# MLA probability transposes: new PSUM placement, relaxed waits before the transposes, and a reordered step list

A Trainium2 kernel in raw Bass, reviewed for correctness before it was run.

## The reference

~~~python
import jax, jax.numpy as jnp
from jax import lax
import numpy as np
D_MODEL = 2048
BATCH = 1
SEQ = 512
DEPTH = 1
CHUNK = 64
WINDOW = 128
WINDOW_CHUNKS = WINDOW // CHUNK
ROPE_THETA = 10000.0
EPS = 1e-6
Q_BLOCK = 128
MASK_VALUE = -1e30
A_HEADS = 16
A_KV_HEADS = 2
A_HEAD_DIM = 64
A_WIDTH = A_HEADS * A_HEAD_DIM
B_HEADS = 8
B_Q_LORA = 512
B_KV_LORA = 256
B_NOPE = 128
B_ROPE = 64
B_V = 128
B_WIDTH = B_HEADS * B_V
MIX_WIDTH = A_WIDTH + B_WIDTH
A_Q_COLS = A_WIDTH
A_K_COLS = A_KV_HEADS * A_HEAD_DIM
A_V_COLS = A_KV_HEADS * A_HEAD_DIM
A_G_COLS = A_WIDTH
B_CQ_COLS = B_Q_LORA
B_CKV_COLS = B_KV_LORA
B_KR_COLS = B_ROPE
B_G_COLS = B_WIDTH
IN_COLS = A_Q_COLS + A_K_COLS + A_V_COLS + A_G_COLS + B_CQ_COLS + B_CKV_COLS + B_KR_COLS + B_G_COLS
kernel_name = "hybrid_swa_sink_mla_gated_block"
def rms_norm(x, w):
    xf = x.astype(jnp.float32)
    y = xf * lax.rsqrt(jnp.mean(xf * xf, axis=-1, keepdims=True) + EPS)
    return (y * w.astype(jnp.float32)).astype(x.dtype)
def rope_tables(positions, dim):
    inv_freq = 1.0 / (ROPE_THETA ** (jnp.arange(0, dim, 2, dtype=jnp.float32) / dim))
    ang = positions.astype(jnp.float32)[:, None] * inv_freq[None, :]
    return jnp.cos(ang), jnp.sin(ang)
def apply_rope(t, cos, sin):
    half = t.shape[-1] // 2
    t1, t2 = t[..., :half], t[..., half:]
    c = cos[None, :, None, :].astype(t.dtype)
    s = sin[None, :, None, :].astype(t.dtype)
    return jnp.concatenate([t1 * c - t2 * s, t2 * c + t1 * s], axis=-1)
def split_columns(h):
    sizes = [A_Q_COLS, A_K_COLS, A_V_COLS, A_G_COLS, B_CQ_COLS, B_CKV_COLS, B_KR_COLS, B_G_COLS]
    offs = [int(o) for o in np.cumsum(sizes)[:-1]]
    return jnp.split(h, offs, axis=-1)
def swa_sink_attention(q, k, v, sinks):
    bsz, seq = q.shape[0], q.shape[1]
    n_chunks = seq // CHUNK
    groups = A_HEADS // A_KV_HEADS
    qc = q.reshape(bsz, n_chunks, CHUNK, A_KV_HEADS, groups, A_HEAD_DIM)
    def band(t):
        tc = t.reshape(bsz, n_chunks, CHUNK, A_KV_HEADS, A_HEAD_DIM)
        shifted = [jnp.pad(tc, ((0, 0), (j, 0), (0, 0), (0, 0), (0, 0)))[:, :n_chunks]
                   for j in range(WINDOW_CHUNKS - 1, -1, -1)]
        return jnp.concatenate(shifted, axis=2)
    kb, vb = band(k), band(v)
    scale = A_HEAD_DIM ** -0.5
    scores = jnp.einsum('bcqhgd,bckhd->bhgcqk', qc, kb).astype(jnp.float32) * scale
    chunk_idx = jnp.arange(n_chunks)[:, None]
    back = (WINDOW_CHUNKS - 1) - jnp.arange(WINDOW_CHUNKS * CHUNK)[None, :] // CHUNK
    valid = (chunk_idx - back) >= 0
    scores = jnp.where(valid[None, None, None, :, None, :], scores, MASK_VALUE)
    sink = jnp.broadcast_to(
        sinks.astype(jnp.float32).reshape(A_KV_HEADS, groups)[None, :, :, None, None, None],
        scores.shape[:-1] + (1,))
    probs = jax.nn.softmax(jnp.concatenate([scores, sink], axis=-1), axis=-1)[..., :-1]
    out = jnp.einsum('bhgcqk,bckhd->bcqhgd', probs.astype(v.dtype), vb)
    return out.reshape(bsz, seq, A_WIDTH)
def mla_attention(q_nope, q_rope, k_nope, k_rope, v):
    bsz, seq = q_nope.shape[0], q_nope.shape[1]
    n_blocks = seq // Q_BLOCK
    scale = (B_NOPE + B_ROPE) ** -0.5
    k_chunk = jnp.arange(seq) // CHUNK
    def to_blocks(t):
        return jnp.moveaxis(t.reshape((bsz, n_blocks, Q_BLOCK) + t.shape[2:]), 1, 0)
    def one_block(args):
        qn, qr, blk = args
        s = (jnp.einsum('bqhd,bkhd->bhqk', qn, k_nope)
             + jnp.einsum('bqhd,bkd->bhqk', qr, k_rope)).astype(jnp.float32) * scale
        q_chunk = (blk * Q_BLOCK + jnp.arange(Q_BLOCK)) // CHUNK
        allowed = k_chunk[None, :] <= q_chunk[:, None]
        s = jnp.where(allowed[None, None], s, MASK_VALUE)
        p = jax.nn.softmax(s, axis=-1)
        return jnp.einsum('bhqk,bkhd->bqhd', p.astype(v.dtype), v)
    out = lax.map(one_block, (to_blocks(q_nope), to_blocks(q_rope), jnp.arange(n_blocks)))
    out = jnp.moveaxis(out, 0, 1)
    return out.reshape(bsz, seq, B_WIDTH)
def setup_inputs(seed: int = 0) -> dict:
    key = jax.random.key(seed)
    ks = jax.random.split(key, 10)
    f32 = jnp.float32
    x = jax.random.normal(ks[0], (BATCH, SEQ, D_MODEL), f32)
    norm_in_w = 1.0 + 0.02 * jax.random.normal(ks[1], (D_MODEL,), f32)
    w_in = jax.random.normal(ks[2], (D_MODEL, IN_COLS), f32) * D_MODEL ** -0.5
    sinks_a = jax.random.normal(ks[3], (A_HEADS,), f32)
    q_a_norm_w = 1.0 + 0.02 * jax.random.normal(ks[4], (B_Q_LORA,), f32)
    w_q_b = jax.random.normal(ks[5], (B_Q_LORA, B_HEADS * (B_NOPE + B_ROPE)), f32) * B_Q_LORA ** -0.5
    kv_a_norm_w = 1.0 + 0.02 * jax.random.normal(ks[6], (B_KV_LORA,), f32)
    w_kv_b = jax.random.normal(ks[7], (B_KV_LORA, B_HEADS * (B_NOPE + B_V)), f32) * B_KV_LORA ** -0.5
    w_out = jax.random.normal(ks[8], (MIX_WIDTH, D_MODEL), f32) * MIX_WIDTH ** -0.5
    final_norm_w = 1.0 + 0.02 * jax.random.normal(ks[9], (D_MODEL,), f32)
    return {"x": x, "norm_in_w": norm_in_w, "w_in": w_in, "sinks_a": sinks_a,
            "q_a_norm_w": q_a_norm_w, "w_q_b": w_q_b, "kv_a_norm_w": kv_a_norm_w,
            "w_kv_b": w_kv_b, "w_out": w_out, "final_norm_w": final_norm_w}
def reference(x, norm_in_w, w_in, sinks_a, q_a_norm_w, w_q_b, kv_a_norm_w, w_kv_b, w_out, final_norm_w):
    bsz, seq = x.shape[0], x.shape[1]
    positions = jnp.arange(seq, dtype=jnp.int32)
    cos_a, sin_a = rope_tables(positions, A_HEAD_DIM)
    cos_b, sin_b = rope_tables(positions, B_ROPE)
    for _ in range(DEPTH):
        h = rms_norm(x, norm_in_w)
        proj = jnp.einsum('bsd,dc->bsc', h, w_in)
        a_q, a_k, a_v, a_g, b_cq, b_ckv, b_kr, b_g = split_columns(proj)
        qa = apply_rope(a_q.reshape(bsz, seq, A_HEADS, A_HEAD_DIM), cos_a, sin_a)
        ka = apply_rope(a_k.reshape(bsz, seq, A_KV_HEADS, A_HEAD_DIM), cos_a, sin_a)
        va = a_v.reshape(bsz, seq, A_KV_HEADS, A_HEAD_DIM)
        out_a = swa_sink_attention(qa, ka, va, sinks_a) * jax.nn.silu(a_g)
        qb = jnp.einsum('bsr,rc->bsc', rms_norm(b_cq, q_a_norm_w), w_q_b)
        qb = qb.reshape(bsz, seq, B_HEADS, B_NOPE + B_ROPE)
        qb_nope = qb[..., :B_NOPE]
        qb_rope = apply_rope(qb[..., B_NOPE:], cos_b, sin_b)
        kvb = jnp.einsum('bsr,rc->bsc', rms_norm(b_ckv, kv_a_norm_w), w_kv_b)
        kvb = kvb.reshape(bsz, seq, B_HEADS, B_NOPE + B_V)
        kb_nope, vb = kvb[..., :B_NOPE], kvb[..., B_NOPE:]
        kb_rope = apply_rope(b_kr[:, :, None, :], cos_b, sin_b)[:, :, 0, :]
        out_b = mla_attention(qb_nope, qb_rope, kb_nope, kb_rope, vb) * jax.nn.silu(b_g)
        mixed = jnp.concatenate([out_a, out_b], axis=-1)
        x = x + jnp.einsum('bsc,cd->bsd', mixed, w_out)
    return rms_norm(x, final_norm_w)
_drawn_inputs = setup_inputs
def setup_inputs(seed=0):
    import zlib
    import numpy as np
    out = dict(_drawn_inputs(seed))
    spreads = {}
    factors = {'norm_in_w': 8.0,
     'sinks_a': 8.0,
     'q_a_norm_w': 8.0,
     'kv_a_norm_w': 8.0,
     'final_norm_w': 2.786}
    for name, (base, spread) in spreads.items():
        noise = np.random.default_rng([zlib.crc32(name.encode()), seed]).standard_normal(out[name].shape)
        drawn = base * np.exp(spread * noise) if base else spread * noise
        out[name] = __import__('jax').numpy.asarray(drawn.astype(out[name].dtype))
    for name, factor in factors.items():
        out[name] = (out[name] * factor).astype(out[name].dtype)
    return out
~~~

## The kernel before

This version passed the check below.

Parts that the change does not touch are left out, as marked.

~~~python
from contextlib import ExitStack
import concourse.bass as bass
import numpy as np
from concourse import mybir
ALU = mybir.AluOpType
ACT = mybir.ActivationFunctionType
AX = mybir.AxisListType
F32 = mybir.dt.float32
F32R = mybir.dt.float32r
BF16 = mybir.dt.bfloat16
P = 128
D_MODEL, SEQ = 2048, 512
CHUNK = 64
EPS = 1e-6
MASK_VALUE = -1e30
A_HEADS, A_KV_HEADS, A_DIM = 16, 2, 64
B_HEADS, B_NOPE, B_ROPE, B_V = 8, 128, 64, 128
Q_LORA, KV_LORA = 512, 256
A_SCALE = A_DIM ** -0.5
B_SCALE = (B_NOPE + B_ROPE) ** -0.5
K_IN = D_MODEL // P
TOK = SEQ // P
A_TILES = A_HEADS * A_DIM // P
B_TILES = B_HEADS * B_V // P
MIX_TILES = A_TILES + B_TILES
CQ_T, CKV_T = Q_LORA // P, KV_LORA // P
CE = 1024
KV0 = 0
CQ0 = KV0 + 8
QA0 = CQ0 + 8
KR0 = QA0 + 16
GT0 = KR0 + 2
PB0 = GT0 + 32
WO0 = PB0 + 12
CHUNKS = WO0 + 32
RAW, HL = 2, 4
AHEAD = 3
T_CQ, T_QA, T_KR, T_GT = 4, 8, 16, 17
T_PB = T_GT + 16
PAIRS = B_HEADS // 2
PB_TILES = 7
A_QUADS, A_CHUNKS = 4, SEQ // CHUNK
AT_SCORES = [{4: 0, 7: 1, 9: 2, 12: 3}] + [{2: 0, 5: 1, 8: 2, 11: 3}] * 3
AT_TRANSPOSE = [{7: 0, 9: 1, 12: 2, 14: 3}] + [{5: 0, 8: 1, 11: 2, 14: 3}] * 3
AT_PV = [{9: 0, 11: 1, 14: 2, 16: 3}] + [{7: 0, 10: 1, 13: 2, 16: 3}] * 3
Q_SPLIT_AT, GATED_AT, LATENT_AT = 13, 1, 11
B_STEPS = ("S0 F S1 L F S2 T0 F S3 T1 F S4 T2 F S5 T3 F S6 F V0 T4 S7 F T5 F T6 F T7 F").split()
B_PIECES = [((0, (0, 1)),), ((1, (0, 1)),), ((2, (0, 1)),), ((3, (0, 1)),), ((4, (0, 1)),), ((4, (2, 3)),), ((5, (0, 1)),),
            ((5, (2, 3)),), ((6, (0, 1)),), ((6, (2, 3)),), ()]
CHUNK_OF_TILE = [(2, 2, 2, 2, 0, 1, 1)] + [(0, 0, 0, 0, 1, 2, 2)] * 3
TILE_ORDER = [(4, 5, 6, 0, 3, 1, 2)] + [(0, 1, 2, 3, 4, 5, 6)] * 3
TILE_POS = [{j: n for n, j in enumerate(order)} for order in TILE_ORDER]
SPLIT = [{j: n for n, j in enumerate(j for j in order if j != 4)} for order in TILE_ORDER]
B_SPLITS = {1: 0, 2: 1, 3: 2, 4: 3, 8: 5, 10: 6}
B_CHUNKS = {0: 0, 5: 1, 6: 2}
B_ROTARY = {6: 0, 7: 1}
M_AT = {1: 1, 2: 2, 4: 3, 5: 4, 7: 5, 9: 6}
OUT_PIECES = [2, 1, 1, 1, 1, 1, 2, 2, 2, 1, 2]
def build(nc, w_stream, x_t, x_nat, gains, final_w, tables, out):
    with ExitStack() as ctx:
        def sem(name):
            return ctx.enter_context(nc.semaphore(name))
        def bank(name):
            return ctx.enter_context(nc.psum_tensor(name, [P, 512], F32))
        base = (nc.sbuf_base + 31) // 32 * 32
        place = [base]
        def at(name, shape, dt, offset):
            return nc.alloc_sbuf_tensor_at(name, shape, dt, offset=offset)
        def region(nbytes):
            start = place[0]
            place[0] += (nbytes + 31) // 32 * 32
            return start
        r_x = region(2 * K_IN * SEQ * 4)
        x_hi = at("x_hi", [P, K_IN, SEQ], F32R, r_x)
        x_lo = at("x_lo", [P, K_IN, SEQ], F32R, r_x + K_IN * SEQ * 4)
        KB = 1024
        cqs_hi = at("cqs_hi", [P, CQ_T, SEQ], F32R, r_x + 32 * KB)
        cqs_lo = at("cqs_lo", [P, CQ_T, SEQ], F32R, r_x + 40 * KB)
        ptb_hi = at("ptb_hi", [P, TOK, SEQ], F32R, r_x + 48 * KB)
        ptb_lo = at("ptb_lo", [P, TOK, SEQ], F32R, r_x + 56 * KB)
        b_tmp = at("b_tmp", [P, 2, SEQ], F32, r_x + 28 * KB)
        r_mixed = region(MIX_TILES * SEQ * 4)
        mixed = at("mixed", [P, MIX_TILES, SEQ], F32, r_mixed)
        w_raw = at("w_raw", [P, RAW, CE], F32, region(RAW * CE * 4))
# ... lines 85 to 90 left out
        preloaded = at("preloaded", [P, 1], F32, region(4))
        ident = at("ident", [P, P], F32, region(512))
        ones = at("ones", [P, P], F32, region(512))
        ident_bf = at("ident_bf", [P, P], BF16, region(256))
# ... lines 95 to 111 left out
        cq = at("cq", [P, CQ_T, SEQ], F32, r_cq)
        kr_hi = at("kr_hi", [P, SEQ], F32R, region(2048))
        kr_lo = at("kr_lo", [P, SEQ], F32R, region(2048))
        r_tmp = region(6144)
        t1 = at("t1", [P, SEQ], F32, r_tmp)
        t2 = at("t2", [P, SEQ], F32, r_tmp + 2048)
        t3 = at("t3", [P, SEQ], F32, r_tmp + 4096)
        r4 = region(36 * KB)
        xs = at("xs", [P, 2, CE], F32, r4)
        sq = at("sq", [P, 2, CE], F32, r4 + 8 * KB)
        acc = at("acc", [P, CE], F32, r4 + 16 * KB)
        ckv = at("ckv", [P, CKV_T, SEQ], F32, r4 + 20 * KB)
        v_t = at("v_t", [P, CHUNK + SEQ], F32, r4 + 24 * KB)
        qs = at("qs", [P, 2, A_CHUNKS, 2, CHUNK], F32R, r4)
        ks_hi = at("ks_hi", [P, CHUNK + SEQ], F32R, r4 + 8 * KB)
        ks_lo = at("ks_lo", [P, CHUNK + SEQ], F32R, r4 + 8 * KB + 2304)
        va = at("va", [P, A_CHUNKS, 2, A_DIM], F32R, r4 + 12 * KB + 512)
        pa = at("pa", [P, 2, 4, P], F32, r4 + 16 * KB + 512)
        o_low = at("o_low", [P, 2, 2, CHUNK], F32, r4 + 20 * KB + 512)
        pta_hi = at("pta_hi", [P, SEQ], F32R, r4 + 21 * KB + 512)
        pta_lo = at("pta_lo", [P, SEQ], F32R, r4 + 23 * KB + 512)
        k_dup = at("k_dup", [P, A_KV_HEADS, SEQ], F32, r4 + 26 * KB + 512)
        v_f = at("v_f", [P, A_CHUNKS, P], F32, r4 + 30 * KB + 512)
        qn_hi, qn_lo, kn_hi, kn_lo, qr, vb_hi, vb_lo = ([] for _ in range(7))
        for par, r in enumerate((r_x, r4)):
            for n, (kept, name) in enumerate(((qn_hi, "qn_hi"), (qn_lo, "qn_lo"), (kn_hi, "kn_hi"), (kn_lo, "kn_lo"), (qr, "qr"))):
                kept.append(at(f"{name}{par}", [P, 2, SEQ], F32R, r + 4 * KB * n))
            vb_hi.append(at(f"vb_hi{par}", [P, TOK, 2 * P], F32R, r + 20 * KB))
            vb_lo.append(at(f"vb_lo{par}", [P, TOK, 2 * P], F32R, r + 24 * KB))
        pb = at("pb", [P, 4, SEQ], F32, r4 + 28 * KB)
        m_at = [r_cq, r_x, r_x + 8 * KB, r_x + 16 * KB, r_x + 32 * KB, r_x + 40 * KB, r_x + 24 * KB, r_x + 48 * KB]
        mx_hi = [at(f"mx_hi{j}", [P, 2, SEQ], F32R, o) for j, o in enumerate(m_at)]
        mx_lo = [at(f"mx_lo{j}", [P, 2, SEQ], F32R, o + 4 * KB) for j, o in enumerate(m_at)]
        y = at("y", [P, TOK, D_MODEL], F32, r4)
        junk = at("junk", [P, SEQ], F32, r4 + 32 * KB)
        assert place[0] <= nc.sbuf_usable_end, place[0]
        B = [bank(f"bank{i}") for i in range(8)]
        w_landed = [sem(f"w_landed{i}") for i in range(RAW)]
        w_hi_ready, w_lo_ready, w_used = sem("w_hi_ready"), sem("w_lo_ready"), sem("w_used")
        x_landed = [sem("x_landed0"), sem("x_landed1")]
        x_hi_ready, x_lo_ready, x_squared, x_summed = sem("x_hi_ready"), sem("x_lo_ready"), sem("x_squared"), sem("x_summed")
        gains_landed, tables_landed, rot_landed = sem("gains_landed"), sem("tables_landed"), sem("rot_landed")
        y0_landed, y_landed = sem("y0_landed"), sem("y_landed")
        consts_set = sem("consts_set")
        norm_sum, norm_total, norm_root, norm_recip = sem("norm_sum"), sem("norm_total"), sem("norm_root"), sem("norm_recip")
        proj_done, proj_evac, gate_evac = sem("proj_done"), sem("proj_evac"), sem("gate_evac")
        rotated, lat_scaled, lat_hi, lat_lo = sem("rotated"), sem("lat_scaled"), sem("lat_hi"), sem("lat_lo")
        v_turned, v_kept, squares = sem("v_turned"), sem("v_kept"), sem("squares")
        a_zeroed, a_q_hi, a_q_lo, a_kv_hi, a_kv_lo = sem("a_zeroed"), sem("a_q_hi"), sem("a_q_lo"), sem("a_kv_hi"), sem("a_kv_lo")
        a_scores, a_max, a_shift, a_exp, a_recip, a_probs = sem("a_scores"), sem("a_max"), sem("a_shift"), sem("a_exp"), sem("a_recip"), sem("a_probs")
        a_low = sem("a_low")
        a_turned, a_pt_hi, a_pt_lo, a_pv, a_out = sem("a_turned"), sem("a_pt_hi"), sem("a_pt_lo"), sem("a_pv"), sem("a_out")
        gate_silu, gated = sem("gate_silu"), sem("gated")
        cqs_split, b_hi, b_lo = sem("cqs_split"), sem("b_hi"), sem("b_lo")
        b_rot_evac, b_rot, b_rot_hi, b_rot_lo = sem("b_rot_evac"), sem("b_rot"), sem("b_rot_hi"), sem("b_rot_lo")
        b_scores, b_max, b_exp, b_recip, b_probs = sem("b_scores"), sem("b_max"), sem("b_exp"), sem("b_recip"), sem("b_probs")
        b_turned, b_pt_hi, b_pt_lo, b_pv, b_out = sem("b_turned"), sem("b_pt_hi"), sem("b_pt_lo"), sem("b_pv"), sem("b_out")
        m_hi, m_lo, m_lo_pool = sem("m_hi"), sem("m_lo"), sem("m_lo_pool")
        o_done, o_evac, o_squared, o_gained, o_sum, o_root = sem("o_done"), sem("o_evac"), sem("o_squared"), sem("o_gained"), sem("o_sum"), sem("o_root")
        o_recip, o_scaled, o_scaled_act, stored = sem("o_recip"), sem("o_scaled"), sem("o_scaled_act"), sem("stored")
        block = ctx.enter_context(nc.Block())
        @block.sync
        def _(sp):
            for j in range(8):
                if j >= RAW:
                    sp.wait_ge(w_lo_ready, j - 1)
                sp.dma_start(w_raw[:, j % RAW, :], w_stream[j, :, :]).then_inc(w_landed[j % RAW], 16)
                if j >= 2:
                    sp.wait_ge(x_lo_ready, j - 1)
                    sp.wait_ge(x_squared, j - 1)
                sp.dma_start(xs[:, j % 2, :], x_t[j, :, :]).then_inc(x_landed[j % 2], 16)
            with sp.Fori(0, (CHUNKS - 8) // RAW) as i:
                for s in range(RAW):
                    sp.wait_ge(w_lo_ready, RAW * i + (7 + s))
                    sp.dma_start(w_raw[:, s, :], w_stream[bass.ds(RAW * i + (8 + s), 1), :, :].rearrange("a p c -> (a p) c"))\
# ... lines 187 to 194 left out
        def _(pool):
# ... lines 196 to 225 left out
            for p in range(PAIRS):
                for f in range(len(B_PIECES)):
                    if p < PAIRS - 1:
                        if f in B_SPLITS:
                            b_tile_low(p + 1, B_SPLITS[f])
                        if f in B_CHUNKS:
                            c = PB0 + 3 * (p + 1) + B_CHUNKS[f] + AHEAD
                            low_part(c, c)
                        if p == PAIRS - 2 and f == 6:
                            mixed_low(0)
                    else:
# ... lines 237 to 256 left out
        def _(act):
# ... lines 258 to 271 left out
            act.dma_start(gain[:, :], gains[:, :]).then_inc(gains_landed, 16)
            act.dma_start(ident[:, :], tables[:, 0:P]).then_inc(tables_landed, 16)
            act.sem_inc(a_exp, 2)
            act.sem_inc(b_exp, 2)
# ... lines 276 to 346 left out
            for t in range(4):
                for hf in range(17):
# ... lines 349 to 352 left out
                    if hf in AT_SCORES[t]:
                        a_exps(t, AT_SCORES[t][hf])
                    if hf % 2 == 0 and hf < 16:
                        high_part(8 * t + (GT0 + AHEAD + hf // 2), GT0 + AHEAD + hf // 2)
                    if hf == Q_SPLIT_AT and t < 3:
                        if t == 1:
                            a_split_k(2)
                        a_split_q(t + 1)
                    if hf == LATENT_AT and t == 3:
                        act.wait_ge(w_used, GT0 + 29)
                        for k in range(CQ_T):
                            act.activation(cqs_hi[:, k, :], cq[:, k, :], ACT.Copy).then_inc(cqs_split, 1)
                    if hf == 12 and t == 3:
                        act.wait_ge(w_used, GT0 + 30)
                        act.dma_start(cos_b[0][:, :], tables[:, P:P + SEQ]).then_inc(rot_landed, 16)
                        act.dma_start(sin_b[0][:, :], tables[:, P + SEQ:P + 2 * SEQ]).then_inc(rot_landed, 16)
                if t == 1:
                    a_split_v(2)
                for ct in range(4):
                    act.wait_ge(gate_evac, 4 * t + (TOK + ct + 1))
                    dst = gate_tmp[:, ct, :] if ct < 2 else mixed[:, 2 * t + A_TILES + ct - 2, :]
                    act.activation(dst, dst, ACT.Silu).then_inc(gate_silu, 1)
            def b_rotary_high(p):
                par = p % 2
                act.wait_ge(b_rot, p + 1)
                act.activation(qr[par][0:64, 0, :], t3[0:64, :], ACT.Copy, scale=B_SCALE)
                act.activation(qr[par][64:128, 1, :], t3[64:128, :], ACT.Copy, scale=B_SCALE).then_inc(b_rot_hi, 1)
            def b_tile_high(p, j):
                idx, n = PB_TILES * p + TILE_POS[p][j], 6 * p + SPLIT[p][j]
                par, bk = p % 2, B[idx % 4]
                scale = B_SCALE if j >= 5 else 1.0
                act.wait_ge(proj_done, T_PB + idx + 1)
                if p > 0:
                    act.wait_ge(b_lo, n - 1)
                    act.activation(b_tmp[:, n % 2, :], bk[:, :], ACT.Copy, scale=scale)
                if j in (1, 2):
                    dst, src = vb_hi[par][:, 2 * j - 2:2 * j, :], bk[:, :].rearrange("p (a b) -> p a b", a=2)
                else:
                    dst, src = {0: kn_hi, 3: kn_hi, 5: qn_hi, 6: qn_hi}[j][par][:, {0: 0, 3: 1, 5: 0, 6: 1}[j], :], bk[:, :]
                act.activation(dst, src, ACT.Copy, scale=scale).then_inc(b_hi, 1)
            def b_expo(w):
                u = w % 8
                n = P * (u % 4 + 1)
                act.wait_ge(b_turned, w + 1)
                act.wait_ge(b_max, w + 1)
                act.activation(pb[:, u % 4, 0:n], B[4 + u % 2][:, 0:n], ACT.Exp, bias=st_b[:, u % 4, 0:1],
                               accum_out=st_b[:, u % 4, 2:3]).then_inc(b_exp, 1)
            def b_pt_high(w):
                i = w % 4
                act.wait_ge(b_turned, w + 5)
                if i == 0:
                    act.wait_ge(b_pv, w // 4 + 1)
                act.activation(ptb_hi[:, 0:i + 1, P * i:P * i + P], B[6][:, 0:P * (i + 1)].rearrange("p (a b) -> p a b", a=i + 1),
                               ACT.Copy).then_inc(b_pt_hi, 1)
            def mixed_high(j):
                if j == 0:
                    act.wait_ge(lat_lo, 2 + CQ_T)
                elif j < 4 or j == 6:
                    act.wait_ge(b_pv, 7)
                elif j < 6:
                    act.wait_ge(proj_done, T_PB + PAIRS * PB_TILES)
                elif j == 7:
                    act.wait_ge(b_pv, 9)
                if j >= 4:
                    act.wait_ge(b_out, 2 * (j - 4) + 3)
                act.activation(mx_hi[j][:, :, :], mixed[:, 2 * j:2 * j + 2, :], ACT.Copy).then_inc(m_hi, 1)
            act.wait_ge(w_used, PB0)
            b_tile_high(0, 5)
            b_rotary_high(0)
            b_tile_high(0, 6)
            for c in range(PB0 + AHEAD, PB0 + AHEAD + 2):
                high_part(c, c)
            for j in (0, 3):
                b_tile_high(0, j)
            preload(ACT.Exp)
            for j in (1, 2):
                b_tile_high(0, j)
            high_part(PB0 + AHEAD + 2, PB0 + AHEAD + 2)
            act.wait_ge(gated, 8)
            act.dma_start(cos_b[1][:, :], tables[:, P:P + SEQ]).then_inc(rot_landed, 16)
            act.dma_start(sin_b[1][:, :], tables[:, P + SEQ:P + 2 * SEQ]).then_inc(rot_landed, 16)
            for p in range(PAIRS):
                f = 0
                for step in B_STEPS:
                    w = 8 * p + (int(step[1]) if step[0] in "ST" else 0)
                    if step[0] == "S":
                        b_expo(w)
                    elif step[0] == "T":
                        b_pt_high(w)
                    elif step[0] == "F":
                        if p < PAIRS - 1:
                            if f == 8:
# ... lines 445 to 447 left out
                            if f in B_CHUNKS:
                                c = PB0 + 3 * (p + 1) + B_CHUNKS[f] + AHEAD
                                high_part(c, c)
                            if p == PAIRS - 2 and f == 6:
                                mixed_high(0)
                        else:
# ... lines 454 to 494 left out
        def _(dve):
# ... lines 496 to 503 left out
            dve.sem_inc(a_out, 1)
            dve.sem_inc(b_pt_lo, 1)
            dve.sem_inc(b_out, 1)
            dve.sem_inc(o_evac, 4)
# ... lines 508 to 523 left out
            dve.wait_ge(tables_landed, 48)
            dve.tensor_copy(ident_bf[:, :], ident[:, :]).then_inc(consts_set, 1)
            dve.wait_ge(x_summed, 7)
            dve.tensor_tensor(t1[:, :], acc[:, 0:SEQ], acc[:, SEQ:CE], ALU.add).then_inc(norm_sum, 1)
# ... lines 528 to 654 left out
            for t in range(4):
                last = None
                for hf in range(17):
                    if hf == GATED_AT and t > 0:
                        gate(t - 1)
                    if last is not None and (hf in AT_TRANSPOSE[t] or hf - 2 in AT_SCORES[t] or hf in AT_SCORES[t]):
                        a_normalise(t, last)
                        last = None
                    if hf in AT_TRANSPOSE[t]:
                        a_pt_low(t, AT_TRANSPOSE[t][hf])
                    if hf in AT_PV[t] and hf < 16:
                        a_take(t, AT_PV[t][hf])
                    if hf in AT_SCORES[t]:
                        a_maxima(t, AT_SCORES[t][hf])
                        last = AT_SCORES[t][hf]
                        if AT_SCORES[t][hf] == 0 and t % 2 == 0:
                            a_split_v(t)
                    if hf == Q_SPLIT_AT and t < 3:
                        if t == 1:
                            a_split_k(2)
                        a_split_q(t + 1)
                    if hf == LATENT_AT and t == 3:
                        for k in range(CQ_T):
                            dve.wait_ge(cqs_split, k + 1)
                            dve.tensor_tensor(cqs_lo[:, k, :], cq[:, k, :], cqs_hi[:, k, :].bitcast(F32), ALU.subtract).then_inc(lat_lo, 1)
                for ct in range(4):
                    dve.wait_ge(proj_done, 4 * t + (T_GT + ct + 1))
                    if ct < 2 and t > 0:
                        dve.wait_ge(gated, 2 * t)
                    dst = gate_tmp[:, ct, :] if ct < 2 else mixed[:, 2 * t + A_TILES + ct - 2, :]
# ... lines 685 to 700 left out
                    dve.wait_ge(b_rot_evac, p + 1)
                    dve.tensor_tensor(t3[:, :], t1[:, :], t2[:, :], ALU.add).then_inc(b_rot, 1)
            def b_tile_low(j):
                par, bk = 0, B[TILE_POS[0][j] % 4]
                dve.wait_ge(b_hi, SPLIT[0][j] + 1)
                if j >= 5:
                    hi, lo = qn_hi[0][:, j - 5, :], qn_lo[0][:, j - 5, :]
                    dve.scalar_tensor_tensor(out=lo, in0=bk[:, :], scalar=B_SCALE, op0=ALU.mult, in1=hi.bitcast(F32), op1=ALU.subtract)\
                        .then_inc(b_lo, 1)
                    return
                if j in (1, 2):
                    dst, hi, src = vb_lo[par][:, 2 * j - 2:2 * j, :], vb_hi[par][:, 2 * j - 2:2 * j, :], bk[:, :].rearrange("p (a b) -> p a b", a=2)
                else:
                    dst, hi, src = kn_lo[par][:, j // 3, :], kn_hi[par][:, j // 3, :], bk[:, :]
                dve.tensor_tensor(dst, src, hi.bitcast(F32), ALU.subtract).then_inc(b_lo, 1)
            def b_rotary_low(p):
                par = p % 2
                dve.wait_ge(b_rot_hi, p + 1)
                dve.scalar_tensor_tensor(out=qr[par][64:128, 0, :], in0=t3[0:64, :], scalar=B_SCALE, op0=ALU.mult,
                                         in1=qr[par][0:64, 0, :].bitcast(F32), op1=ALU.subtract)
                dve.scalar_tensor_tensor(out=qr[par][0:64, 1, :], in0=t3[64:128, :], scalar=B_SCALE, op0=ALU.mult,
                                         in1=qr[par][64:128, 1, :].bitcast(F32), op1=ALU.subtract).then_inc(b_rot_lo, 1)
            def b_maxima(w):
                u = w % 8
                n = P * (u % 4 + 1)
                dve.wait_ge(b_scores, w + 1)
                dve.reduce_max(st_b[:, u % 4, 0:1], B[4 + u % 2][:, 0:n], AX.X, negate=True).then_inc(b_max, 1)
            def b_normalise(w):
                u = w % 8
                n = P * (u % 4 + 1)
                dve.wait_ge(b_exp, w + 3)
                dve.reciprocal(st_b[:, u % 4, 3:4], st_b[:, u % 4, 2:3]).then_inc(b_recip, 1)
                dve.wait_ge(b_recip, w + 1)
                dve.tensor_scalar(pb[:, u % 4, 0:n], pb[:, u % 4, 0:n], st_b[:, u % 4, 3:4], None, ALU.mult).then_inc(b_probs, 1)
            def b_pt_low(w):
                i = w % 4
                dve.wait_ge(b_pt_hi, w + 1)
                dve.tensor_tensor(ptb_lo[:, 0:i + 1, P * i:P * i + P], B[6][:, 0:P * (i + 1)].rearrange("p (a b) -> p a b", a=i + 1),
                                  ptb_hi[:, 0:i + 1, P * i:P * i + P].bitcast(F32), ALU.subtract).then_inc(b_pt_lo, 1)
            def b_take(head):
                dve.wait_ge(b_pv, head + 2)
                m = mixed[:, A_TILES + head, :]
                dve.tensor_tensor(m, B[7][:, :], m, ALU.mult).then_inc(b_out, 1)
            for part in range(2):
                b_rotary(0, part)
            b_tile_low(5)
            b_rotary_low(0)
            b_tile_low(6)
            gate(3)
            for j in (0, 3, 1, 2):
                b_tile_low(j)
            dve.wait_ge(gate_silu, 16)
            for p in range(PAIRS):
                f, late = 0, None
                for step in B_STEPS:
                    w = 8 * p + (int(step[1]) if step[0] in "ST" else 0)
                    if step[0] == "S":
                        if late is not None:
                            b_normalise(late)
                        b_maxima(w)
                        late = w
                        continue
                    if step[0] == "T":
                        if late is not None:
                            b_normalise(late)
                            late = None
                        b_pt_low(w)
                    elif step == "V0":
                        continue
                    elif step == "L":
                        if p > 0:
                            b_take(2 * p - 1)
                        continue
                    else:
                        if p < PAIRS - 1:
# ... lines 776 to 812 left out
        def _(pe):
            def three(dst, ah, al, bh, bl, start, stop, frees_chunk=False):
# ... lines 815 to 817 left out
                pe.matmul(dst, al, bh, start=False, stop=False)
                return pe.matmul(dst, ah, bl, start=False, stop=stop)
            def columns(s, banks, tiles, ks, frees_chunk, width=SEQ):
                for ct in tiles:
                    for n, k in enumerate(ks):
                        o = width * n + P * ct
                        ins = three(B[banks[ct]][:, :], w_hi[:, s % HL, o:o + P], w_lo[:, s % HL, o:o + P],
                                    x_hi[:, k, :], x_lo[:, k, :], k == 0, k == K_IN - 1, frees_chunk and ct == tiles[0] and n == 0)
                    if ks[-1] == K_IN - 1:
                        ins.then_inc(proj_done, 1)
# ... lines 828 to 852 left out
            for s in range(8):
                pe.wait_ge(w_lo_ready, CQ0 + s + 1)
                for ct in range(4):
                    if s == 0 and ct == 3:
                        pe.wait_ge(norm_root, 1)
                    columns(CQ0 + s, (4, 5, 6, 7), (ct,), (2 * s, 2 * s + 1), ct == 0)
            for s in range(16):
                first = s < 8
                pe.wait_ge(w_lo_ready, QA0 + s + 1)
                for ct in range(4):
                    if s == 0:
                        pe.wait_ge(proj_evac, ct + 1)
                    if s == 8 and ct == 0:
                        pe.wait_ge(norm_root, 3)
                        pe.wait_ge(v_kept, 1)
                    columns(QA0 + s, (0, 1, 2, 3) if first else (4, 5, 6, 7), (ct,), (2 * (s % 8), 2 * (s % 8) + 1), ct == 0)
                if s == 3:
                    pe.wait_ge(proj_evac, T_QA)
                    pe.wait_ge(tables_landed, 48)
                    for c in range(A_CHUNKS):
                        ins = pe.transpose(B[6 + c // 4][:, P * (c % 4):P * (c % 4) + P], v_t[:, CHUNK * c:CHUNK * c + P], ident[:, :])
                    ins.then_inc(v_turned, 1)
                    pe.wait_ge(norm_sum, 2)
# ... lines 876 to 882 left out
            def a_score(t, u):
                slot = u % 2
                pe.wait_ge(a_exp, A_QUADS * t + u + 1)
                for c in range(2):
                    keys = slice(CHUNK * (2 * u + c), CHUNK * (2 * u + c) + P)
                    for m in range(2):
                        dst = B[4 + slot][:, P * (2 * c + m):P * (2 * c + m) + P]
                        q = qs[:, m, 2 * u + c, :, :].rearrange("p e q -> p (e q)")
                        pe.matmul(dst, q, ks_hi[:, keys], start=c == 0 and m == 0, stop=False)
                        ins = pe.matmul(dst, q, ks_lo[:, keys], start=False, stop=u > 0 and c == 1 and m == 1)
                if u == 0:
                    none = B[4 + slot][:, 0:2 * P].rearrange("p (m b) -> p m b", m=2)[:, :, 0:CHUNK]
                    ins = pe.matmul(none, ident_bf[:, :], mask_bf[:, 0, :, :], start=False, stop=True)
                ins.then_inc(a_scores, 1)
            def a_transpose(t, u):
# ... lines 898 to 900 left out
                for k in range(4):
                    ins = pe.transpose(B[6][:, P * k:P * k + P], pa[:, slot, k, :], ident[:, :])
                ins.then_inc(a_turned, 1)
            def a_product(t, i):
# ... lines 905 to 934 left out
            def bank_free(idx):
                if idx < 4:
                    pe.wait_ge(gate_evac, 4 * 4 + idx + 1)
                    return
                p, pos = divmod(idx - 4, PB_TILES)
                j = TILE_ORDER[p][pos]
                if j == 4:
                    pe.wait_ge(b_rot_evac, p + 1)
                elif p == 0:
                    pe.wait_ge(b_lo, SPLIT[0][j] + 1)
                else:
                    pe.wait_ge(b_hi, 6 * p + SPLIT[p][j] + 1)
            def b_project(p, j, ks):
                idx = PB_TILES * p + TILE_POS[p][j]
                bk = B[idx % 4]
                c = PB0 + 3 * p + CHUNK_OF_TILE[p][j]
                slot = c % HL
                last = ks[-1] == (CKV_T if j < 4 else CQ_T) - 1
                if ks[0] == 0:
                    bank_free(idx)
                    pe.wait_ge(w_lo_ready, c + 1)
                if j in (1, 2):
                    for tt in range(2):
                        tok = 2 * (j - 1) + tt
                        for k in ks:
                            o = 512 + 256 * k
                            ins = three(bk[:, 256 * tt:256 * tt + 256], ckv_hi[:, k, P * tok:P * tok + P], ckv_lo[:, k, P * tok:P * tok + P],
                                        w_hi[:, slot, o:o + 256], w_lo[:, slot, o:o + 256], k == 0, k == CKV_T - 1)
                else:
                    rhs_hi, rhs_lo = (ckv_hi, ckv_lo) if j < 4 else (cqs_hi, cqs_lo)
                    step = P if j == 4 else 2 * P
                    for k in ks:
                        o = step * k + (P if j in (3, 6) else 0)
                        if p == 0 and j == 4:
                            pe.wait_ge(lat_lo, 3 + k)
                        ins = three(bk[:, :], w_hi[:, slot, o:o + P], w_lo[:, slot, o:o + P], rhs_hi[:, k, :], rhs_lo[:, k, :],
                                    k == 0, last and k == ks[-1], k == 0 and j in (0, 4, 5))
                if last:
                    ins.then_inc(proj_done, 1)
            def b_score(w):
                h, i, par = w % 8 // 4, w % 4, w // 8 % 2
                n = P * (i + 1)
                pe.wait_ge(b_exp, w + 1)
                if i == 0:
                    pe.wait_ge(b_rot_lo, w // 8 + 1)
                    pe.wait_ge(b_lo, 3 + h if w < 8 else 6 * (w // 8) + 5 + h)
                dst = B[4 + w % 2][:, 0:n]
                q = slice(P * i, P * i + P)
                pe.matmul(dst, qr[par][:, h, q], kr_hi[:, 0:n], start=True, stop=False)
                pe.matmul(dst, qr[par][:, h, q], kr_lo[:, 0:n], start=False, stop=False)
                three(dst, qn_hi[par][:, h, q], qn_lo[par][:, h, q], kn_hi[par][:, h, 0:n], kn_lo[par][:, h, 0:n], False, False)
                pe.matmul(B[4 + w % 2][:, n - CHUNK:n], ident_bf[:, :], mask_bf[:, 1, 0, :], start=False, stop=True).then_inc(b_scores, 1)
            def b_transpose(w):
                pe.wait_ge(b_probs, w + 1)
                pe.wait_ge(b_pt_lo, w + 1)
                for kt in range(w % 4 + 1):
                    ins = pe.transpose(B[6][:, P * kt:P * kt + P], pb[:, w % 4, P * kt:P * kt + P], ident[:, :])
                ins.then_inc(b_turned, 1)
            def b_product(head):
                h, par = head % 2, head // 2 % 2
                pe.wait_ge(b_pt_lo, 4 * head + 5)
                pe.wait_ge(b_out, head + 1)
                if head == 0:
                    pe.wait_ge(a_out, 17)
                    pe.wait_ge(b_lo, 6)
                for kt in range(TOK):
                    v = slice(P * h, P * h + P)
                    ins = three(B[7][:, P * kt:SEQ], vb_hi[par][:, kt, v], vb_lo[par][:, kt, v],
                                ptb_hi[:, kt, P * kt:SEQ], ptb_lo[:, kt, P * kt:SEQ], kt == 0, kt == TOK - 1)
                ins.then_inc(b_pv, 1)
            def mixed_split(s):
                if s < 7:
                    pe.wait_ge(m_lo_pool, s + 1)
                else:
                    pe.wait_ge(m_lo, 1)
            def out_rows(n, s, t, frees_chunk):
                slot = (WO0 + s) % HL
                for kk in range(2):
                    ins = three(B[t][:, :], mx_hi[s][:, kk, P * t:P * t + P], mx_lo[s][:, kk, P * t:P * t + P],
                                w_hi[:, slot, SEQ * kk:SEQ * kk + SEQ], w_lo[:, slot, SEQ * kk:SEQ * kk + SEQ],
                                s == 0 and kk == 0, s == 7 and kk == 1, frees_chunk and kk == 0)
                if s == 7:
                    ins.then_inc(o_done, 1)
            for j in TILE_ORDER[0]:
                b_project(0, j, (0, 1) if j < 4 else (0, 1, 2, 3))
            for p in range(PAIRS):
                f = 0
                for step in B_STEPS:
                    if step[0] == "S":
                        b_score(8 * p + int(step[1]))
                    elif step[0] == "T":
                        b_transpose(8 * p + int(step[1]))
                    elif step == "V0":
                        b_product(2 * p)
                    elif step == "L":
                        if p > 0:
                            b_product(2 * p - 1)
                    else:
                        if p < PAIRS - 1:
                            if p == 0 and f == 0:
                                pe.wait_ge(b_lo, 6)
                            for j, ks in B_PIECES[f]:
# ... lines 1037 to 1061 left out
            for t in range(TOK):
                for s in range(4, 8):
                    if t == 0:
                        pe.wait_ge(w_lo_ready, WO0 + 24 + s + 1)
                    out_rows(3, s, t, t == 0 and s == 4)
def laid_out_weights(w_in, w_q_b, w_kv_b, w_out):
    def cols(*parts):
        return np.concatenate(parts, axis=1)
    def chunked(w, ks):
        k, c = w.shape
        return w.reshape(k // (P * ks), ks, P, c).transpose(0, 2, 1, 3).reshape(-1, P, ks * c)
    a_w, kv_w = A_HEADS * A_DIM, A_KV_HEADS * A_DIM
    o = np.cumsum([0, a_w, kv_w, kv_w, a_w, Q_LORA, KV_LORA, B_ROPE, B_HEADS * B_V])
# ... lines 1075 to 1094 left out
    assert stream.shape == (CHUNKS, P, CE)
    return np.ascontiguousarray(stream)
def rotary_tables():
    half = A_DIM // 2
    inv_freq = np.float32(1) / (np.float32(10000.0) ** (np.arange(0, A_DIM, 2, dtype=np.float32) / np.float32(A_DIM)))
    ang = np.arange(SEQ, dtype=np.float32)[None, :] * inv_freq.astype(np.float32)[:, None]
    cos, sin = np.cos(ang.astype(np.float64)), np.sin(ang.astype(np.float64))
    assert half == 32 and A_DIM == B_ROPE
    cos = np.concatenate([cos] * 4, axis=0)
    sin = np.concatenate([-sin, sin] * 2, axis=0)
    return np.ascontiguousarray(np.concatenate([np.eye(P), cos, sin], axis=1).astype(np.float32))
def kernel(x, norm_in_w, w_in, sinks_a, q_a_norm_w, w_q_b, kv_a_norm_w, w_kv_b, w_out, final_norm_w):
    import concourse.bacc as bacc
# ... lines 1108 to 1121 left out
    args = [nc.dram_tensor(name, a.shape, mybir.dt.from_np(a.dtype), kind="ExternalInput").ap() for name, a in arrays.items()]
    args.append(nc.dram_tensor("out", (1, SEQ, D_MODEL), F32, kind="ExternalOutput").ap())
    build(nc, *args)
    r = run_bass_kernel_spmd(nc, [arrays], core_ids=[0])
    return r.results[0]["out"]
~~~

## The change

The change stops TensorE from waiting, before half of the probability transposes, until the previous transposed block has been split into its high and low parts. A placement table gives each of the eight transposes of a head pair a bank and a starting column: neighbouring small blocks sit side by side in bank 6, and the seventh goes into score bank 4, which is idle by then. Waits that the placement makes unnecessary are dropped or lowered by one, and the next pair's first score gains a wait so that bank 4 is not overwritten early. T3 also moves behind a filler step, so that projection work covers its latency.

~~~diff
--- before.py
+++ after.py
@@ -43,9 +43,10 @@
 AT_SCORES = [{4: 0, 7: 1, 9: 2, 12: 3}] + [{2: 0, 5: 1, 8: 2, 11: 3}] * 3
 AT_TRANSPOSE = [{7: 0, 9: 1, 12: 2, 14: 3}] + [{5: 0, 8: 1, 11: 2, 14: 3}] * 3
 AT_PV = [{9: 0, 11: 1, 14: 2, 16: 3}] + [{7: 0, 10: 1, 13: 2, 16: 3}] * 3
 Q_SPLIT_AT, GATED_AT, LATENT_AT = 13, 1, 11
-B_STEPS = ("S0 F S1 L F S2 T0 F S3 T1 F S4 T2 F S5 T3 F S6 F V0 T4 S7 F T5 F T6 F T7 F").split()
+B_STEPS = ("S0 F S1 L F S2 T0 F S3 T1 F S4 T2 F S5 F T3 S6 F V0 T4 S7 F T5 F T6 F T7 F").split()
+T_BANK, T_COL = (6, 6, 6, 6, 6, 6, 4, 6), (0, P, P, 0, 0, P, 0, 0)
 B_PIECES = [((0, (0, 1)),), ((1, (0, 1)),), ((2, (0, 1)),), ((3, (0, 1)),), ((4, (0, 1)),), ((4, (2, 3)),), ((5, (0, 1)),),
             ((5, (2, 3)),), ((6, (0, 1)),), ((6, (2, 3)),), ()]
 CHUNK_OF_TILE = [(2, 2, 2, 2, 0, 1, 1)] + [(0, 0, 0, 0, 1, 2, 2)] * 3
 TILE_ORDER = [(4, 5, 6, 0, 3, 1, 2)] + [(0, 1, 2, 3, 4, 5, 6)] * 3
@@ -145,8 +146,11 @@
         y = at("y", [P, TOK, D_MODEL], F32, r4)
         junk = at("junk", [P, SEQ], F32, r4 + 32 * KB)
         assert place[0] <= nc.sbuf_usable_end, place[0]
         B = [bank(f"bank{i}") for i in range(8)]
+        def turned(w):
+            u, n = w % 8, P * (w % 4 + 1)
+            return B[T_BANK[u]][:, T_COL[u]:T_COL[u] + n]
         w_landed = [sem(f"w_landed{i}") for i in range(RAW)]
         w_hi_ready, w_lo_ready, w_used = sem("w_hi_ready"), sem("w_lo_ready"), sem("w_used")
         x_landed = [sem("x_landed0"), sem("x_landed1")]
         x_hi_ready, x_lo_ready, x_squared, x_summed = sem("x_hi_ready"), sem("x_lo_ready"), sem("x_squared"), sem("x_summed")
@@ -401,9 +405,9 @@
                 i = w % 4
                 act.wait_ge(b_turned, w + 5)
                 if i == 0:
                     act.wait_ge(b_pv, w // 4 + 1)
-                act.activation(ptb_hi[:, 0:i + 1, P * i:P * i + P], B[6][:, 0:P * (i + 1)].rearrange("p (a b) -> p a b", a=i + 1),
+                act.activation(ptb_hi[:, 0:i + 1, P * i:P * i + P], turned(w).rearrange("p (a b) -> p a b", a=i + 1),
                                ACT.Copy).then_inc(b_pt_hi, 1)
             def mixed_high(j):
                 if j == 0:
                     act.wait_ge(lat_lo, 2 + CQ_T)
@@ -734,9 +738,9 @@
                 dve.tensor_scalar(pb[:, u % 4, 0:n], pb[:, u % 4, 0:n], st_b[:, u % 4, 3:4], None, ALU.mult).then_inc(b_probs, 1)
             def b_pt_low(w):
                 i = w % 4
                 dve.wait_ge(b_pt_hi, w + 1)
-                dve.tensor_tensor(ptb_lo[:, 0:i + 1, P * i:P * i + P], B[6][:, 0:P * (i + 1)].rearrange("p (a b) -> p a b", a=i + 1),
+                dve.tensor_tensor(ptb_lo[:, 0:i + 1, P * i:P * i + P], turned(w).rearrange("p (a b) -> p a b", a=i + 1),
                                   ptb_hi[:, 0:i + 1, P * i:P * i + P].bitcast(F32), ALU.subtract).then_inc(b_pt_lo, 1)
             def b_take(head):
                 dve.wait_ge(b_pv, head + 2)
                 m = mixed[:, A_TILES + head, :]
@@ -974,8 +978,10 @@
             def b_score(w):
                 h, i, par = w % 8 // 4, w % 4, w // 8 % 2
                 n = P * (i + 1)
                 pe.wait_ge(b_exp, w + 1)
+                if w % 8 == 0 and w > 0:
+                    pe.wait_ge(b_pt_lo, w)
                 if i == 0:
                     pe.wait_ge(b_rot_lo, w // 8 + 1)
                     pe.wait_ge(b_lo, 3 + h if w < 8 else 6 * (w // 8) + 5 + h)
                 dst = B[4 + w % 2][:, 0:n]
@@ -985,11 +991,14 @@
                 three(dst, qn_hi[par][:, h, q], qn_lo[par][:, h, q], kn_hi[par][:, h, 0:n], kn_lo[par][:, h, 0:n], False, False)
                 pe.matmul(B[4 + w % 2][:, n - CHUNK:n], ident_bf[:, :], mask_bf[:, 1, 0, :], start=False, stop=True).then_inc(b_scores, 1)
             def b_transpose(w):
                 pe.wait_ge(b_probs, w + 1)
-                pe.wait_ge(b_pt_lo, w + 1)
+                if w % 8 in (1, 5, 7):
+                    pe.wait_ge(b_pt_lo, w)
+                elif w % 8 != 6:
+                    pe.wait_ge(b_pt_lo, w + 1)
                 for kt in range(w % 4 + 1):
-                    ins = pe.transpose(B[6][:, P * kt:P * kt + P], pb[:, w % 4, P * kt:P * kt + P], ident[:, :])
+                    ins = pe.transpose(turned(w)[:, P * kt:P * kt + P], pb[:, w % 4, P * kt:P * kt + P], ident[:, :])
                 ins.then_inc(b_turned, 1)
             def b_product(head):
                 h, par = head % 2, head // 2 % 2
                 pe.wait_ge(b_pt_lo, 4 * head + 5)
~~~

## The check

The check is the build for the chip, then a run in the instruction-level simulator with its race detector on. The run must end, and the outputs must be finite and agree with the reference within bounds. The ways it can end:

A. it passes
B. a data race: two accesses to the same memory (SBUF, PSUM or DRAM) that nothing orders, a PSUM bank conflict among them
C. a semaphore race: a wait that different increments can meet, or an increment or clear that is not ordered with a wait and can change what the wait sees
D. deadlock or hang: instructions wait on each other for ever, whether the build finds the cycle, the simulator stops, or the run times out
E. NaN or inf turns up in an output or on the way
F. wrong values: finite, but they differ from the reference by more than the check allows
G. a read of memory that was never written or still holds another tile's data, or an access out of bounds
H. the build refuses the kernel: no space, an operand or instruction that the hardware rules do not allow, or a check of the builder such as low-precision accumulation
I. the chip stops the program with an error

## The review, before the run

**Counts.** DVE starts `b_pt_lo` at 1 and each `b_pt_low` adds one. A wait for `w+1` therefore covers the low parts of 0..w-1, and a wait for `w` covers 0..w-2. The placement by u = w % 8 is:
- u0: B6[0:128]
- u1: B6[128:384]
- u2: B6[128:512]
- u3: B6[0:512]
- u4: B6[0:128]
- u5: B6[128:384]
- u6: B4[0:384]
- u7: B6[0:512]

**Bytes, transpose by transpose.**
- T0, T2, T3 and T4 wait for `w+1`, so every earlier reader of B6 is finished. Safe.
- T7 waits for `w`, so lows through T5 are done; T6 is in bank 4. Safe.
- T6 has no `b_pt_lo` wait. Its `b_probs` wait implies `b_normalise(6)`, hence `b_expo(6)` and `b_maxima(6)`, the last readers of the S6 scores in B4. S7 uses B5. Safe.
- The next S0 in B4 has `pe.wait_ge(b_pt_lo, w)`. At w=8 this is 1 + 7, so low(6) is done, and high(6) before it. Safe.
- T1 and T5 wait only for `w`. Their bytes, 128:384, are disjoint from T0's or T4's 0:128, but the bank is the same.

**Bank 6 at T1 and T5.** After T0, ACT reads B6[0:128] in `b_pt_high(0)`, and DVE then reads it in `b_pt_low(0)`. The old wait for `w+1` held T1 until that DVE read had finished. What remains for T1 is:
- `b_pt_lo >= 1`, met by the initial increment.
- `b_probs >= 2`, met by `b_normalise(1)`. DVE runs that before `b_pt_low(0)`.
- S3 ahead of it in PE order waits for `b_exp >= 4`, which is the initial 2 plus `b_expo(0)` and `b_expo(1)`. ACT issues both before its T0 step.
- The filler between them waits on old projection evacuations and on weight chunks, neither of which follows `b_pt_high(0)`.

So nothing orders the PE write of T1 against ACT's or DVE's read of T0's block in the same bank on the same partitions. T5 against T4 has the same shape: `b_probs >= 6` comes from `b_normalise(5)`. After that DVE still has to run `b_normalise(6)`, which waits for `b_expo(6)`, before `b_pt_low(4)`. Real overlap is plausible, because removing that stall is the purpose of the change.

The Trainium skill's PSUM page says two engines on one bank and 32-partition quadrant collide even at disjoint columns, and that guarding must be by bank, not address. In the visible code every other hand-over between PE and a reader frees a whole bank, so nothing in the version that passed shows column sharing being accepted.

**Written bits.** A later transpose may clear the bank's bits but leaves the data. Several transposes already shared one bank before a read, so values survive.

**Deadlock.** PE, ACT and DVE walk the same `B_STEPS`, with 11 `F` steps before and after, so F indices keep their meaning. Moving T3 still leaves it ahead of S7's exponential (`b_turned >= 8`) and ahead of V0 (`b_pt_lo >= 4*head+5`). S8's new wait needs low(6), whose inputs all precede S8 on PE. No cycle is visible. The omitted last-pair fillers cannot be fully checked.

**Semaphores.** `b_pt_lo` rises only on DVE and `b_turned` only on PE, both in program order. No ambiguous wait.

**SBUF.** `pb` slots still wait for `b_turned`. `ptb_hi` and `ptb_lo` still wait for `b_pv` at i = 0, and products still wait for all four lows of their head.

**Shapes.** `turned(w)` stays within 512 columns. Slicing and rearranging an access pattern already occurs elsewhere. All three users call the same helper. Numerics are unchanged.

**Least trust:** `if w % 8 in (1, 5, 7): pe.wait_ge(b_pt_lo, w)`, for u = 1 and 5. The doubt left is whether the detector judges PSUM by bank or by bytes.

A 0.31, B 0.60, C 0.01, D 0.03, E 0.01, F 0.02, G 0.01, H 0.01, I 0.00

Forecast: B.

## The result

The version failed with a data race.

~~~text
PsumBankConflict: PSUM bank conflict (core 0): Activation READ(bank6) and the earlier PE WRITE(bank6) both use PSUM bank 6, partitions 0-31, and nothing orders them: the earlier instruction is PE instruction #1984 and engine Activation is only synchronized with PE instructions through #1964. Two engines may not access one 2048-byte PSUM bank within the same 32-partition quadrant at the same time, reads included and whether or not their bytes overlap (here partitions 0-127 on PE and 0-127 on Activation): the bank is one single-ported RAM per partition and the hardware does not arbitrate. On trn2 the NEFF runs to completion and NRT reports TRAINIUM_NC_ERROR_TYPE_PSUM_COLLISION (NRT_EXEC_COMPLETED_WITH_ERR, code 1004), a colliding read can return corrupted data and a colliding Activation or DVE write is mostly dropped; measured for every pairing of a PE write, an Activation read or write and a DVE read or write in one block, clean across quadrants and across banks. Order the two with a semaphore wait, or put them on different banks. (neuron-cc's scheduler fences such pairs, in a pass concourse does not run; Tile serializes the accesses to each PSUM bank.)
Prior Instruction I-4760 :  PE Matmult out=[dt.float32@bank6_set+256:[[512, 128], [1, 128]]] in=[dt.float32@ident_64_set:[[128, 128], [1, 128]], dt.float32@pb_118_set+640:[[2048, 128], [1, 128]]] start_tensor_calc=True stop_tensor_calc=True is_transpose=True tile_size=(128, 128) tile_position=(0, 0)  update:S[b_turned]++1
Current Instruction I-1003 : ACT Activation wait:S[b_pv]>=1 out=[dt.float32r@ptb_hi_53_set:[[2048, 128], [1, 128]]] in=[dt.float32@bank6_set:[[512, 128], [1, 128]], 0, 1, 0] func=ActivationFunctionType.Copy  update:S[b_pt_hi]++1
~~~

## The repair

A later version passed the same check. Against the failing version:

~~~diff
--- before.py
+++ after.py
@@ -39,19 +39,19 @@
 T_PB = T_GT + 16
 PAIRS = B_HEADS // 2
 PB_TILES = 7
 A_QUADS, A_CHUNKS = 4, SEQ // CHUNK
 AT_SCORES = [{4: 0, 7: 1, 9: 2, 12: 3}] + [{2: 0, 5: 1, 8: 2, 11: 3}] * 3
 AT_TRANSPOSE = [{7: 0, 9: 1, 12: 2, 14: 3}] + [{5: 0, 8: 1, 11: 2, 14: 3}] * 3
 AT_PV = [{9: 0, 11: 1, 14: 2, 16: 3}] + [{7: 0, 10: 1, 13: 2, 16: 3}] * 3
 Q_SPLIT_AT, GATED_AT, LATENT_AT = 13, 1, 11
 B_STEPS = ("S0 F S1 L F S2 T0 F S3 T1 F S4 T2 F S5 F T3 S6 F V0 T4 S7 F T5 F T6 F T7 F").split()
-T_BANK, T_COL = (6, 6, 6, 6, 6, 6, 4, 6), (0, P, P, 0, 0, P, 0, 0)
+T_BANK = (6, 6, 6, 6, 6, 6, 4, 6)
 B_PIECES = [((0, (0, 1)),), ((1, (0, 1)),), ((2, (0, 1)),), ((3, (0, 1)),), ((4, (0, 1)),), ((4, (2, 3)),), ((5, (0, 1)),),
             ((5, (2, 3)),), ((6, (0, 1)),), ((6, (2, 3)),), ()]
 CHUNK_OF_TILE = [(2, 2, 2, 2, 0, 1, 1)] + [(0, 0, 0, 0, 1, 2, 2)] * 3
 TILE_ORDER = [(4, 5, 6, 0, 3, 1, 2)] + [(0, 1, 2, 3, 4, 5, 6)] * 3
 TILE_POS = [{j: n for n, j in enumerate(order)} for order in TILE_ORDER]
 SPLIT = [{j: n for n, j in enumerate(j for j in order if j != 4)} for order in TILE_ORDER]
 B_SPLITS = {1: 0, 2: 1, 3: 2, 4: 3, 8: 5, 10: 6}
 B_CHUNKS = {0: 0, 5: 1, 6: 2}
 B_ROTARY = {6: 0, 7: 1}
@@ -143,19 +143,19 @@
         m_at = [r_cq, r_x, r_x + 8 * KB, r_x + 16 * KB, r_x + 32 * KB, r_x + 40 * KB, r_x + 24 * KB, r_x + 48 * KB]
         mx_hi = [at(f"mx_hi{j}", [P, 2, SEQ], F32R, o) for j, o in enumerate(m_at)]
         mx_lo = [at(f"mx_lo{j}", [P, 2, SEQ], F32R, o + 4 * KB) for j, o in enumerate(m_at)]
         y = at("y", [P, TOK, D_MODEL], F32, r4)
         junk = at("junk", [P, SEQ], F32, r4 + 32 * KB)
         assert place[0] <= nc.sbuf_usable_end, place[0]
         B = [bank(f"bank{i}") for i in range(8)]
         def turned(w):
             u, n = w % 8, P * (w % 4 + 1)
-            return B[T_BANK[u]][:, T_COL[u]:T_COL[u] + n]
+            return B[T_BANK[u]][:, 0:n]
         w_landed = [sem(f"w_landed{i}") for i in range(RAW)]
         w_hi_ready, w_lo_ready, w_used = sem("w_hi_ready"), sem("w_lo_ready"), sem("w_used")
         x_landed = [sem("x_landed0"), sem("x_landed1")]
         x_hi_ready, x_lo_ready, x_squared, x_summed = sem("x_hi_ready"), sem("x_lo_ready"), sem("x_squared"), sem("x_summed")
         gains_landed, tables_landed, rot_landed = sem("gains_landed"), sem("tables_landed"), sem("rot_landed")
         y0_landed, y_landed = sem("y0_landed"), sem("y_landed")
         consts_set = sem("consts_set")
         norm_sum, norm_total, norm_root, norm_recip = sem("norm_sum"), sem("norm_total"), sem("norm_root"), sem("norm_recip")
         proj_done, proj_evac, gate_evac = sem("proj_done"), sem("proj_evac"), sem("gate_evac")
@@ -986,19 +986,19 @@
                     pe.wait_ge(b_lo, 3 + h if w < 8 else 6 * (w // 8) + 5 + h)
                 dst = B[4 + w % 2][:, 0:n]
                 q = slice(P * i, P * i + P)
                 pe.matmul(dst, qr[par][:, h, q], kr_hi[:, 0:n], start=True, stop=False)
                 pe.matmul(dst, qr[par][:, h, q], kr_lo[:, 0:n], start=False, stop=False)
                 three(dst, qn_hi[par][:, h, q], qn_lo[par][:, h, q], kn_hi[par][:, h, 0:n], kn_lo[par][:, h, 0:n], False, False)
                 pe.matmul(B[4 + w % 2][:, n - CHUNK:n], ident_bf[:, :], mask_bf[:, 1, 0, :], start=False, stop=True).then_inc(b_scores, 1)
             def b_transpose(w):
                 pe.wait_ge(b_probs, w + 1)
-                if w % 8 in (1, 5, 7):
+                if w % 8 == 7:
                     pe.wait_ge(b_pt_lo, w)
                 elif w % 8 != 6:
                     pe.wait_ge(b_pt_lo, w + 1)
                 for kt in range(w % 4 + 1):
                     ins = pe.transpose(turned(w)[:, P * kt:P * kt + P], pb[:, w % 4, P * kt:P * kt + P], ident[:, :])
                 ins.then_inc(b_turned, 1)
             def b_product(head):
                 h, par = head % 2, head // 2 % 2
                 pe.wait_ge(b_pt_lo, 4 * head + 5)
~~~

## Which parts matter

Each of these was run through the same check:

- only the part of the repair at lines 152 to 152 (from `return B[T_BANK[u]][:, T_COL[u]:T_COL[u] + n]`) of the failing version: failed with a data race, as before
- only the part of the repair at lines 995 to 995 (from `if w % 8 in (1, 5, 7):`) of the failing version: passed the check

## Why

**The fault.** These lines let T1 and T5 start too early:

`if w % 8 in (1, 5, 7):`
`    pe.wait_ge(b_pt_lo, w)`

DVE starts the semaphore with `dve.sem_inc(b_pt_lo, 1)`, and each `b_pt_low` adds one. At w = 1 the wait asks for 1, which the initial increment already meets. The version before asked for `w + 1` = 2, reached only when `b_pt_low(0)` had finished.

The placement `T_COL` gives T0 columns 0:128 and T1 columns 128:384. The bytes are disjoint, but both blocks are in bank 6 and cover all 128 partitions.

**Matching the message.**
- The PE instruction writes `bank6_set+256` and reads `pb_118_set+640`. A `pb` slot is 512 columns, so 640 is slot 1, kt = 1. The destination is `T_COL` 128 plus 128 = 256. This is the last transpose of a block with w % 4 = 1.
- The Activation reads 128 columns from the start of bank 6, with `wait:S[b_pv]>=1`. In `b_pt_high`, `act.wait_ge(b_pv, w // 4 + 1)` runs only for i = 0, so the value 1 means w = 0.
- `act.wait_ge(b_turned, w + 5)` asks for 5 at w = 0. This orders the read after T0 but not against T1.
- Between T0 and T1, PE runs the filler with f = 2 (tile j = 2, 12 matmuls) and S3 (6 matmuls). T1 adds two transposes. The total is 20, the distance from #1964 to #1984. So #1964 fits T0, provided the omitted filler body projects those pieces, `three` issues three matmuls (its first lines are omitted) and waits are not numbered.

T1's other waits do not help. `b_probs >= 2` comes from `b_normalise(1)`, which DVE runs before `b_pt_low(0)`. S3's `b_exp >= 4` is the initial 2 plus `b_expo(0)` and `b_expo(1)`, both ahead of `b_pt_high(0)` on ACT. DVE's read in `b_pt_low(0)` is unordered in the same way; the run stopped at the ACT read.

**The repair.** Changing line 995 to `if w % 8 == 7:` sends u = 1 and u = 5 to the branch with `pe.wait_ge(b_pt_lo, w + 1)`. T1 then waits for `b_pt_low(0)`, which itself waits on `b_pt_hi`, so both readers of T0's block are done. This line alone passed. It is a real ordering, so it cures the fault.

Removing `T_COL` has nothing to do with the cure. That part alone failed with a data race as before, and line 995 alone passed with the column offsets still in place. Once the wait is back, the offsets gain nothing.

The rest of the change stayed in the passing version:
- T6 in bank 4, without a `b_pt_lo` wait;
- T7 with its wait for `w`;
- the added wait before the first score of later pairs;
- the moved T3.

**Not settled.** The message shows only T1 against T0. By the code, T5 against T4 has the same gap: `b_pt_lo >= 5` covers lows 0 to 3 only. A version that repairs T1 alone was not run. No timing is shown, so what the restored waits cost is unknown.

## On a chip

It could do harm on a chip: the PSUM page reports that a TensorE write and a ScalarE or VectorE read in one bank and quadrant collide even at disjoint columns, ending with status 1004 and mostly wrong data for the reader. Whether T1's write and the read of T0's block would really overlap in time is not shown by any run.

## The review in hindsight

The review named the cause and chose the right letter. The deciding step was to treat "disjoint" as insufficient: "Their bytes, 128:384, are disjoint from T0's or T4's 0:128, but the bank is the same." It then closed the other possible orderings of T1 one by one: the initial increment of `b_pt_lo`, `b_normalise(1)`, S3's `b_exp` count and the filler's waits. The tool's pair, T1's PE write against ACT's read for w = 0, is one of the pairs it listed.

It also cleared T6, T7 and S8's new wait, and the passing version keeps all three.

The one weak spot is the weight of 0.31 on A, for the doubt "whether the detector judges PSUM by bank or by bytes". The check counts a PSUM bank conflict as a data race, and the PSUM rule the review cited is by bank, so that doubt deserved less.

## What to carry to other kernels

When a change packs two PSUM blocks side by side so that a wait can be relaxed, check the order by bank and 32-partition quadrant; disjoint columns give no right to overlap a TensorE write with another engine's read. Count the relaxed wait with its initial increments: here the wait for 1 was met before any reader had run. Moving a block to another bank can justify a weaker wait, as T6 in bank 4 does for T7, but the new bank's other users must then be checked, as the wait added before S8 shows; moving it to other columns of the same bank cannot.
